# A change to a kernel

A Trainium2 kernel in raw Bass. Each change is traced through the code before it is run; then its result is given, and at the end why.

## The inputs

From the reference program:

~~~python
D_MODEL = 1024
BATCH = 1
SEQ = 256
DEPTH = 2
N_MIXERS = 4
Q_BLOCK = 128
GATHER_CHUNK = 16
MAX_POS_OFFSET = 4096
MLA_HEADS = 8
MLA_NOPE = 128
MLA_ROPE = 64
MLA_V = 128
MLA_Q_RANK = 256
MLA_KV_RANK = 256
ROPE_BASE = 10000.0
MOBA_HEADS = 8
MOBA_HD = 128
MOBA_BLOCK = 256
MOBA_TOPK = 3
NSA_HEADS = 8
NSA_GROUPS = 2
NSA_HD = 128
NSA_CMP_LEN = 32
NSA_CMP_STRIDE = 16
NSA_SEL_BLOCK = 64
NSA_SEL_TOPN = 16
NSA_WINDOW = 512
NSA_FORCE_BONUS = 100.0
SB_HEADS = 8
SB_HD = 128
D_FF = 2816
CONV_W = 3
LN_EPS = 1e-5
RMS_EPS = 1e-6
NEG = -1e30
TINY = 1e-30
DEEPNORM_ALPHA = (2 * DEPTH) ** 0.25
DEEPNORM_BETA = (8 * DEPTH) ** -0.25
HEAD_DIM = 64
A_Q_HEADS = 8
A_KV_HEADS = 2
A_GROUP = A_Q_HEADS // A_KV_HEADS
WINDOW = 128
BLOCK = 128
B_HEADS = 8
A_WIDTH = A_Q_HEADS * HEAD_DIM
A_KV_WIDTH = A_KV_HEADS * HEAD_DIM
B_WIDTH = B_HEADS * HEAD_DIM
ATTN_WIDTH = A_WIDTH + B_WIDTH
ATTN_IN = sum(ATTN_SPLITS)
REL_BUCKETS = 32
REL_MAX_EXACT = 16
REL_MAX_DIST = 128
LRU_BLOCKS = 8
def setup_inputs(seed=0):
    out = dict(first_inputs(seed))
    for name, value in second_inputs(seed + 1).items():
        if name != "x":
            out[name + "_2"] = value
    return out
def setup_inputs(seed=0):
    import zlib
    import numpy as np
    out = dict(_drawn_inputs(seed))
    spreads = {}
    factors = {'ffn_conv_b': 8.0,
     'mla_q_norm': 8.0,
     'mla_kv_norm': 8.0,
     'rel_bias_2': 8.0,
     'norm_g_2': 7.186,
     'ada_b_2': 3.603,
     'attn_sinks_2': 64.0,
     'attn_b_f_2': 4.105,
     'lru_conv_b_2': 6.17,
     'lru_w_a_2': 3.219,
     'lru_b_a_2': 64.0,
     'lru_b_x_2': 33.728}
    for name, (base, spread) in spreads.items():
        noise = np.random.default_rng([zlib.crc32(name.encode()), seed]).standard_normal(out[name].shape)
        drawn = base * np.exp(spread * noise) if base else spread * noise
        out[name] = __import__('jax').numpy.asarray(drawn.astype(out[name].dtype))
    for name, factor in factors.items():
        out[name] = (out[name] * factor).astype(out[name].dtype)
    return out
~~~

## The kernel

This version passes the check below. Parts that the changes do not touch are left out, as marked.

~~~python
from contextlib import ExitStack
import numpy as np
import concourse.bass as bass
from concourse import mybir
P = 128
D = 1024
KT = D // P
S = 256
QB = S // P
DFF = 2816
FT = DFF // P
FI = FT // 2
HEADS = 8
NOPE, ROPE, VD = 128, 64, 128
MLA_RANK = 256
HD2 = 64
CONV2 = 4
BUCKETS, EXACT, MAXDIST = 32, 16, 128
ALPHA = 4.0 ** 0.25
LN_EPS, RMS_EPS = 1e-5, 1e-6
NEG = -1e30
CAUSAL = P + S
LRU_C = 8.0
MAGIC = 1.5 * 2.0 ** 23
_a = np.float32(np.floor(2 * np.pi * 2 ** 8) / 2 ** 8)
_b = np.float32(np.floor((2 * np.pi - float(_a)) * 2 ** 19) / 2 ** 19)
TURN = [float(_a), float(_b), float(np.float32(2 * np.pi - float(_a) - float(_b)))]
PI_DOWN = float(np.nextafter(np.float32(np.pi), np.float32(0)))
ALU = mybir.AluOpType
ACT = mybir.ActivationFunctionType
AX = mybir.AxisListType
# ... lines 32 to 34 left out
RAW = 3
UNITS = 6
UL = 1024
AHEAD = UNITS - 1
MODRAW = 2
LRU_EARLY = 1
SD = 3
SKEW = 8
TAIL = 3
VZ = 10
C_ID, C_SWAP32, C_SWAP64, C_DUP, C_DUPS = (i * P for i in range(5))
C_MASK = 5 * P
C_COL = C_MASK + CAUSAL
C_SELF, C_SEL1 = C_COL + 6, C_COL + 14
C_BUCKET = C_COL + 22
C_END = C_BUCKET + 2 * S
PB = [
# ... lines 52 to 91 left out
    def cols(key, src, n0, n=256, copies=1):
        out.append((key, [(src[:, n0:n0 + n].rearrange("(k p) c -> p k c", p=P), i * n) for i in range(copies)],
                    n * copies))
    def rows2(name, src):
        for m in range(4):
            out.append(((name, m), [(src[m * 256:(m + 1) * 256, :].rearrange("(k p) c -> p k c", p=P), 0)], D))
    def ffn(i):
        for it in range(FI + 1):
            if it < FI:
                cols(("ffa", i, it), w["ffn_w_in"][i], it * 256)
                cols(("ffb", i, it), w["ffn_w_in"][i], DFF + it * 256)
            if it:
                src = w["ffn_w_out"][i][(it - 1) * 256:it * 256, :]
                out.append((("ffo", i, it - 1), [(src.rearrange("(k p) c -> p k c", p=P), 0)], 1024))
# ... lines 106 to 153 left out
    def rows(g, parts):
        for k in range(KT):
            out.append((g, k, [(src[k * P:(k + 1) * P, a:b], at) for src, a, b, at in parts]))
# ... lines 157 to 172 left out
def build(nc, w, consts, out):
# ... lines 174 to 179 left out
    NG = 1 + max(g for g, _, _ in mods)
    NU = 2 * len(chunks)
    def unit0(*key):
        return 2 * chunk_of[key]
    landed, count = [], [0] * RAW
    for n, (_, parts, _) in enumerate(chunks):
        count[n % RAW] += 16 * len(parts)
        landed.append(count[n % RAW])
    early = range(MODRAW, MODRAW + RAW + 1)
    mod_slot = [n % MODRAW for n in range(len(mods))]
    mod_landed, count = [], [0] * MODRAW
    for n, (_, _, parts) in enumerate(mods):
        if n in early:
            mod_landed.append(16)
        else:
            count[mod_slot[n]] += 16 * len(parts)
            mod_landed.append(count[mod_slot[n]])
    with ExitStack() as ctx:
        def sb(name, shape, dt=F32):
            return ctx.enter_context(nc.sbuf_tensor(name, shape, dt))
        sems = {}
        def sem(name):
            if name not in sems:
                sems[name] = ctx.enter_context(nc.semaphore(name))
            return sems[name]
# ... lines 205 to 207 left out
        w_lo = sb("w_lo", [P, UNITS, UL], F32R)
        h_hi = sb("h_hi", [P, KT * S], F32R)
        h_lo = sb("h_lo", [P, KT * S], F32R)
        o_hi = sb("o_hi", [P, KT * S], F32R)
        o_lo = sb("o_lo", [P, KT * S], F32R)
        x = sb("x", [P, QB * D])
# ... lines 214 to 235 left out
        ebias = nc.dram_tensor("ebias", [8, SKEW, CAUSAL], F32, kind="Internal").ap()
        bank = [ctx.enter_context(nc.psum_tensor(f"bank{i}", [P, 512], F32)) for i in range(8)]
        def tiles(t, a, b):
            return t[:, a * S:b * S]
        def grid(ap, n):
            return ap.rearrange("p (n s) -> p n s", n=n)
        def row_times(ap, n):
            return ap.rearrange("p (n s) -> p n s", n=1).broadcast_to([P, n, S])
        def head_cols(t, n):
            return t[:, n * CAUSAL:(n + 1) * CAUSAL]
        def const(at, n=1):
            return cst[:, at:at + n]
        def vtile(t, n, a=0, b=P):
            return vv[:, (t * 12 + n) * P + a:(t * 12 + n) * P + b]
# ... lines 250 to 268 left out
        def xrows(t, h=None):
            return x[:, t * D:(t + 1) * D] if h is None else x[:, t * D + 512 * h:t * D + 512 * h + 512]
        def qrows(t, h):
            return qz[:, t * D + 512 * h:t * D + 512 * h + 512]
# ... lines 273 to 279 left out
        N_SUM, N_SQ, N_PIVOT, N_MEAN, N_DIFF, N_ND, N_OFF, N_STD, N_R, N_NB = 0, 2, 4, 5, 6, 7, 8, 9, 10, 11
        N_DUMMY, N_EPS = 20, 21
        turn_index = {n: i for i, n in enumerate(sorted((0, 1, 2, 4, 5)))}
        def nst(t, a, n=1):
            return nstat[:, 24 * t + a:24 * t + a + n]
        norm_src = {0: "x", 1: "x", 2: "x", 4: "q", 5: "q"}
        norm_h = {0: 1, 1: 2, 2: 3, 4: 4, 5: 5}
        norm_projection = {0: 0, 1: 1, 2: 2, 4: 3, 5: 4}
        def stage(name, n):
            return sem(name + ("_rows" if n == 4 else ""))
        def order(n):
            return 0 if n == 4 else n - (n > 4)
        def h_slot(m):
            return bank[4 + m // 2][:, (m % 2) * S:(m % 2 + 1) * S]
# ... lines 294 to 302 left out
        def unit_ap(ring, u):
            n = u // 2
            half_len = length[n] // 2
            return ring[:, (u % UNITS) * UL:(u % UNITS) * UL + half_len]
        w_hi_f, w_lo_f = w_hi[:, :, :].rearrange("p a b -> p (a b)"), w_lo[:, :, :].rearrange("p a b -> p (a b)")
        def hi(u):
            return unit_ap(w_hi_f, u)
        def lo(u):
            return unit_ap(w_lo_f, u)
        def raw_unit(u):
            n = u // 2
            half_len = length[n] // 2
            return raw[:, n % RAW, (u % 2) * half_len:(u % 2 + 1) * half_len]
        HEAD = {"mla": 0, "moba": 8, "swa": 16, "fgt": 24}
        SCALE = {"mla": (NOPE + ROPE) ** -0.5, "moba": 128 ** -0.5, "swa": HD2 ** -0.5, "fgt": HD2 ** -0.5}
# ... lines 318 to 322 left out
        def early_slot(n):
            return raw[:, n - MODRAW, :] if n < MODRAW + RAW else vv[:, 0:2048]
# ... lines 325 to 362 left out
        N_PARAM = sum(len(rows) for rows in PB) - 2
# ... lines 364 to 366 left out
            def modulation(a, b):
                for n in range(a, b):
                    slot = mod_slot[n]
                    if n > MODRAW:
                        last = n - MODRAW if n - MODRAW not in early else slot
                        pool.wait_ge(sem("mod_summed"), last + 1)
                    for src, at in mods[n][2]:
                        pool.dma_start(modraw[:, slot, at:at + src.shape[1]], src).then_inc(
                            sem(f"mod_in{slot}"), 16)
# ... lines 376 to 383 left out
            def alibi_table(h):
                if h >= 2:
                    pool.wait_ge(sem("shifted"), 8 + h - 1)
                pool.tensor_scalar(alibi[h % 2], dist, -(2.0 ** -(h + 1)) / SCALE["moba"], None,
                                   ALU.mult).then_inc(sem("alibi"), 1)
# ... lines 389 to 415 left out
        def _(pe):
            fold_n = [0]
            def start_unit(u):
                pe.wait_ge(sem("w_hi_ready"), u + 1)
                pe.wait_ge(sem("w_lo_ready"), u + 1)
            def feature_product(dst, u, cut, a_hi, a_lo, first, last):
                pe.matmul(dst, cut(hi(u)), a_hi, start=first, stop=False, skip_group_check=True)
                pe.matmul(dst, cut(hi(u)), a_lo, start=False, stop=False, skip_group_check=True)
                return pe.matmul(dst, cut(lo(u)), a_hi, start=False, stop=last, skip_group_check=True)
            def token_product(dst, u, cut, a_hi, a_lo, first, last):
                pe.matmul(dst, a_hi, cut(hi(u)), start=first, stop=False, skip_group_check=True)
                pe.matmul(dst, a_hi, cut(lo(u)), start=False, stop=False, skip_group_check=True)
                return pe.matmul(dst, a_lo, cut(hi(u)), start=False, stop=last, skip_group_check=True)
            def columns_chunk(key, dst, a, width=256, e=None, heads=None):
                u0 = unit0(*key)
                step = min(width, P)
                for u in (u0, u0 + 1):
                    start_unit(u)
                    for k in range(4):
                        kt = 4 * (u - u0) + k
                        if e is not None:
                            pe.wait_ge(sem("h_ready"), 8 * e + kt + 1)
                        if heads is not None:
                            pe.wait_ge(sem("o_ready"), heads[kt])
                        for f in range(width // step):
                            at = k * width + f * step
                            ins = feature_product(dst[0:step, f * S:(f + 1) * S], u,
                                                  lambda r: r[:, at:at + step], tiles(a[0], kt, kt + 1),
                                                  tiles(a[1], kt, kt + 1), kt == 0 and f == 0, kt == KT - 1)
                    if u == u0:
                        ins.then_inc(sem("w_used"), 1)
                return ins
            def end_chunk(ins):
                ins.then_inc(sem("w_used"), 1)
            def turn(key):
                n = turn_of[key]
                if n >= 4:
                    pe.wait_ge(sem("turn_read"), n - 3)
                return bank[n % 4]
            def fold(g, b, parts=range(4)):
                pe.wait_ge(sem("mod_summed"), mod_end[g])
                for part in parts[:mod_width[g] // (4 * P)]:
                    n = fold_n[0]
                    if n >= 2:
                        pe.wait_ge(sem("fold_summed"), n - 1)
                    if part in row_parts.get(g, ()):
                        ins = pe.matmul(bank[b[n % 2]][:, :], ones[:, :], modacc[g][:, part * 512:part * 512 + 512],
                                        start=True, stop=True)
                    else:
                        for i in range(4):
                            at = (4 * part + i) * P
                            ins = pe.transpose(bank[b[n % 2]][:, i * P:(i + 1) * P], modacc[g][:, at:at + P], ident)
                    ins.then_inc(sem("fold_turned"), 1)
                    fold_n[0] += 1
            def norm_turns(n):
                src = x if norm_src[n] == "x" else qz
                i = turn_index[n]
                for t in range(2):
                    for m in range(KT):
                        if m % 4 == 0:
                            if t and m == 0:
                                pe.wait_ge(sem("xn_dve"), i + 1)
                            else:
                                pe.wait_ge(sem("xn_act"), 3 * i + 1 + (2 if t else m // 4))
                        if t == 0 and m % 2 == 0:
                            pe.wait_ge(sem("acc_read"), 4 * norm_projection[n] + m // 2 + 1)
                        ins = pe.transpose(h_slot(m)[:, t * P:(t + 1) * P], src[:, t * D + m * P:t * D + (m + 1) * P],
                                           ident)
                        if t and m % 2:
                            ins.then_inc(sem("xn_turned"), 1)
            def attention(kind, scores, value, pair):
                h0 = HEAD[kind]
                for t in range(HEADS + 3):
                    if t < HEADS:
                        g = h0 + t
                        if t >= 2:
                            pe.wait_ge(sem("shifted"), g - 1)
                        b = bank[t % 2]
                        ops = scores(t)
                        for i, (q, k) in enumerate(ops):
                            pe.matmul(b[:, 0:P], q[:, 0:P], k[:, 0:P], start=i == 0, stop=i == len(ops) - 1,
                                      skip_group_check=True)
                        for i, (q, k) in enumerate(ops):
                            ins = pe.matmul(b[:, P:CAUSAL], q[:, P:S], k[:, 0:S], start=False,
                                            stop=i == len(ops) - 1, skip_group_check=True)
                        ins.then_inc(sem("scores"), 1)
                    if 2 <= t < HEADS + 2:
                        g = h0 + t - 2
                        pe.wait_ge(sem("prob_ready"), g + 1)
                        if t >= 4:
                            pe.wait_ge(sem("probT_ready"), g - 1)
                        b = bank[2 + t % 2]
                        for i in range(3):
                            ins = pe.transpose(b[:, i * P:(i + 1) * P],
                                               prob[:, (g % SD) * CAUSAL + i * P:(g % SD) * CAUSAL + (i + 1) * P],
                                               ident)
                        ins.then_inc(sem("prob_turned"), 1)
                    if t >= 3:
                        h = t - 3
                        g = h0 + h
                        pe.wait_ge(sem("probT_ready"), g + 1)
                        n = (h // 2 if pair else h)
                        if n >= 2 and not (pair and h % 2):
                            pe.wait_ge(sem("pair_read" if pair else "o_ready"), outs0[kind] + n - 1)
                        dst = bank[(4, 7)[n % 2]][:, 0:S]
                        pt = head_cols(probT, g % 2)
                        first = not (pair and h % 2)
                        pe.matmul(dst, value(h, 0), pt[:, 0:S], start=first, stop=False, skip_group_check=True)
                        ins = pe.matmul(dst[:, P:S], value(h, 1), pt[:, S:CAUSAL], start=False, stop=True,
                                        skip_group_check=True)
                        ins.then_inc(sem("head_out"), 1)
            outs0 = {"mla": 0, "moba": 8, "swa": 0, "fgt": 4}
# ... lines 528 to 530 left out
            def row_block(u, a, k, t, h, first, last):
                return token_product(bank[4 + 2 * t + h][:, :], u, lambda r: r[:, 512 * h:512 * h + 512],
                                     a[0][:, k * S + t * P:k * S + (t + 1) * P],
                                     a[1][:, k * S + t * P:k * S + (t + 1) * P], first, last)
            BLOCKS = [(0, 0), (0, 1), (1, 0), (1, 1)]
            def out_projection(name, g=None, parts=range(4)):
                u0 = unit0(name, 0)
                ready = heads[name]
                for kt in range(KT - TAIL):
                    start_unit(u0 + kt)
                    pe.wait_ge(sem("o_ready"), ready[kt])
                    for t, h in ((0, 1), (1, 0), (0, 0), (1, 1)) if kt == 0 else BLOCKS:
                        if kt == 0 and name in ("mla_o", "moba_o") and t == h:
                            pe.wait_ge(sem("o_ready"), ready[6 + t])
                        ins = row_block(u0 + kt, (o_hi, o_lo), kt, t, h, kt == 0, False)
                    ins.then_inc(sem("w_used"), 1)
                if g is not None:
# ... lines 548 to 551 left out
                for t, h in BLOCKS:
                    for kt in range(KT - TAIL, KT):
                        ins = row_block(u0 + kt, (o_hi, o_lo), kt, t, h, False, kt == KT - 1)
                        if (t, h) == BLOCKS[-1] and kt < KT - 1:
                            ins.then_inc(sem("w_used"), 1)
                    ins.then_inc(sem("w_used" if (t, h) == BLOCKS[-1] else "acc_done"), 1)
            def ffn(l):
                for i in range(FI + 1):
                    n = l * FI + i
                    if i < FI:
                        if n:
                            pe.wait_ge(sem("ff_conv"), 2 * n)
                        end_chunk(columns_chunk(("ffa", l, i), bank[0], (h_hi, h_lo),
                                                e=None if i else (1, 3)[l]))
                        if n:
                            pe.wait_ge(sem("ff_gated"), n)
                        end_chunk(columns_chunk(("ffb", l, i), bank[1], (h_hi, h_lo)))
                    if l == 0 and i == FI - 3:
                        fold(3, (2, 3))
# ... lines 571 to 574 left out
                    if i:
# ... lines 576 to 578 left out
                        if i < FI:
                            for u in (u0, u0 + 1):
                                start_unit(u)
                                deferred = i == FI - 1 and u > u0
                                for t, h in BLOCKS[:3] if deferred else BLOCKS:
                                    ins = row_block(u, (o_hi, o_lo), slot(u), t, h, i == 1 and u == u0, False)
                                if not deferred:
                                    ins.then_inc(sem("w_used"), 1)
                        else:
                            for u in (u0, u0 + 1):
                                start_unit(u)
                            for t, h in BLOCKS[:3]:
                                for u in (u0, u0 + 1):
                                    ins = row_block(u, (o_hi, o_lo), slot(u), t, h, False, u > u0)
                                ins.then_inc(sem("acc_done"), 1)
                            held = 2 * ((n - 2) % 2) + 1
                            row_block(unit0("ffo", l, FI - 2) + 1, (o_hi, o_lo), held, 1, 1, False, False).then_inc(sem("w_used"), 1)
                            row_block(u0, (o_hi, o_lo), slot(u0), 1, 1, False, False).then_inc(sem("w_used"), 1)
                            row_block(u0 + 1, (o_hi, o_lo), slot(u0 + 1), 1, 1, False, True).then_inc(sem("w_used"), 1)
            pe.wait_ge(sem("ident_in"), 16)
            pe.wait_ge(sem("c_in"), 32)
# ... lines 600 to 622 left out
            for j in range(2):
                end_chunk(columns_chunk(("mla_in", j), bank[j], (h_hi, h_lo), e=None if j else 0))
            pe.wait_ge(sem("fold_summed"), 4)
            pe.wait_ge(sem("bias_row"), 1)
            for j in range(2):
                if j:
                    end_chunk(columns_chunk(("mla_in", 2), bank[2], (h_hi, h_lo), 64))
                pe.wait_ge(sem("c_squared"), j + 1)
                if j:
# ... lines 632 to 642 left out
            for j in range(2):
# ... lines 644 to 647 left out
                for u in (u0, u0 + 1):
                    start_unit(u)
                    kt = u - u0
                    a = tiles(o_hi, kt, kt + 1), tiles(o_lo, kt, kt + 1)
                    for h in range(4):
                        feature_product(bank[5 + h // 2][:, (h % 2) * S:(h % 2 + 1) * S], u,
# ... lines 654 to 674 left out
                for u in (u0, u0 + 1):
                    start_unit(u)
                    kt = u - u0
                    a = tiles(o_hi, 2 + kt, 3 + kt), tiles(o_lo, 2 + kt, 3 + kt)
                    for h in range(4):
                        feature_product(bank[h // 2][:, (h % 2) * S:(h % 2 + 1) * S], u,
# ... lines 681 to 702 left out
            for i in range(8):
                end_chunk(columns_chunk(("moba_in", i), turn(("moba_in", i)), (h_hi, h_lo), e=None if i else 2))
                if i >= 6:
                    fold(5, (5, 6), (0, 1) if i == 6 else (2, 3))
            def token_chunk(key):
                b = turn(key)
                u0 = unit0(*key)
                for u in (u0, u0 + 1):
                    start_unit(u)
                    for k in range(4):
                        kt = 4 * (u - u0) + k
                        for t in range(2):
                            at = kt * S + t * P
                            ins = token_product(b[:, t * S:(t + 1) * S], u, lambda r: r[:, k * 256:(k + 1) * 256],
                                                h_hi[:, at:at + P], h_lo[:, at:at + P], kt == 0 and t == 0,
                                                kt == KT - 1)
                    if u == u0:
# ... lines 720 to 731 left out
            key = ("a_kv", 0)
            end_chunk(columns_chunk(key, turn(key), (h_hi, h_lo), e=4))
            key = ("f", 0)
            end_chunk(columns_chunk(key, turn(key), (h_hi, h_lo), 16))
            fold(8, (5, 6))
            for name in ("a_q", "b_q"):
                for m in range(2):
                    end_chunk(columns_chunk((name, m), turn((name, m)), (h_hi, h_lo)))
            pe.wait_ge(sem("turn_read"), turn_of[("a_kv", 0)] + 1)
            pe.matmul(bank[4][:, 0:S], const(C_SWAP64, P), tiles(kk, 8, 9), start=True, stop=True)
# ... lines 742 to 745 left out
            for m in range(2):
                end_chunk(columns_chunk(("b_k", m), turn(("b_k", m)), (h_hi, h_lo)))
            for m in range(2):
                token_chunk(("b_v", m))
# ... lines 750 to 763 left out
            for m in range(4):
                key = ("a_gate", m)
                end_chunk(columns_chunk(key, turn(key), (h_hi, h_lo)))
            pe.wait_ge(sem("turn_read"), turn_of[("a_gate", 1)] + 1)
            fold(9, (2, 3))
            out_projection("attn_o")
            norm_turns(5)
            for m in range(4):
                key = ("xr", m)
                end_chunk(columns_chunk(key, turn(key), (h_hi, h_lo), e=None if m else 5))
            for m in range(LRU_EARLY):
                key = ("l_gate", m)
                end_chunk(columns_chunk(key, turn(key), (h_hi, h_lo)))
            pe.wait_ge(sem("turn_read"), turn_of[("l_gate", LRU_EARLY - 1)] + 1)
            for i, name in enumerate(("w_a", "w_x")):
                u0 = unit0(name, 0)
                for u in (u0, u0 + 1):
                    start_unit(u)
                    for k in range(4):
# ... lines 783 to 785 left out
                        ins = feature_product(bank[4 * i + n // 2][:, (n % 2) * S:(n % 2 + 1) * S], u,
                                              lambda r: r[:, k * P:(k + 1) * P], tiles(o_hi, n, n + 1),
                                              tiles(o_lo, n, n + 1), True, True)
                    ins.then_inc(sem("w_used"), 1)
            pe.wait_ge(sem("rg_read"), 8)
            for m in range(LRU_EARLY, 4):
                key = ("l_gate", m)
                end_chunk(columns_chunk(key, turn(key), (h_hi, h_lo)))
            pe.wait_ge(sem("rg_read"), 16)
            out_projection("lru_o", 10)
        @block.scalar
        def _(act):
            nxt = [0]
            def ahead(u):
                while nxt[0] <= min(u, NU - 1):
                    v = nxt[0]
                    if v % 2 == 0:
                        act.wait_ge(sem(f"w_in{v // 2 % RAW}"), landed[v // 2])
                    if v >= UNITS:
                        act.wait_ge(sem("w_used"), v - UNITS + 1)
                    act.activation(hi(v), raw_unit(v), ACT.Copy).then_inc(sem("w_hi_ready"), 1)
                    nxt[0] += 1
            def product(*key):
                u = unit0(*key) + 1
                ahead(u + AHEAD)
                act.wait_ge(sem("w_used"), u + 1)
            def h_high(e, m, src):
                act.activation(tiles(h_hi, m, m + 1), tiles(src, m, m + 1), ACT.Identity,
                               bias=lncol[:, 16 * e + 8 + m:16 * e + 9 + m],
                               scale=lncol[:, 16 * e + m:16 * e + m + 1]).then_inc(sem("h_hi_ready"), 1)
            def gate_bias(p):
                act.dma_start(grow[:, :], gate_row[p].broadcast_to([P, D])).then_inc(sem("grow_in"), 16)
            def ln_rows(n):
                act.dma_start(gain_row[n], w["ln_g"][n // 2, n % 2:n % 2 + 1, :].broadcast_to([P, D])).then_inc(
                    sem("rows_in"), 16)
                act.dma_start(offset_row[n], w["ln_b"][n // 2, n % 2:n % 2 + 1, :].broadcast_to([P, D])).then_inc(
                    sem("rows_in"), 16)
            def sqrt_table():
                act.activation(nst(0, N_DUMMY), ones[:, 0:1], ACT.Sqrt)
            def squares(n, t, h, centre=False):
                if centre:
                    ins = act.activation(qrows(t, h), xrows(t, h), ACT.Square, bias=nst(t, N_PIVOT),
                                         accum_out=nst(t, N_SQ + h))
                else:
                    ins = act.activation(qrows(t, h), xrows(t, h), ACT.Square, accum_out=nst(t, N_SQ + h))
                ins.then_inc(stage("squared", n), 1)
            def centred_squares(n, t, h):
                if h == 0:
                    act.wait_ge(sem("pivot"), 2 * n + t + 1)
                else:
                    act.wait_ge(sem("z_ready"), 4 * n + 2 * t + 2)
                squares(n, t, h, True)
            def root(n, t):
                act.wait_ge(stage("squared", n), 4 * order(n) + 2 * t + 2)
                act.wait_ge(stage("offset_ready", n), 2 * order(n) + t + 1)
                act.activation(nst(t, N_STD), nst(t, N_SQ + 1), ACT.Sqrt, bias=nst(t, N_OFF), scale=1.0 / D).then_inc(
                    stage("rooted", n), 1)
            def normed(n, t, h):
                act.wait_ge(stage("recip_ready", n), 2 * order(n) + t + 1)
                if norm_src[n] == "x":
                    ins = act.activation(xrows(t, h), xrows(t, h), ACT.Identity, bias=nst(t, N_NB), scale=nst(t, N_R))
                else:
                    ins = act.activation(qrows(t, h), xrows(t, h), ACT.Copy, scale=nst(t, N_R))
                ins.then_inc(sem("xn_act"), 1)
            def evict(n):
                e, i = norm_h[n], turn_index[n]
                def high(m):
                    act.wait_ge(sem("h_evicted"), 8 * i + m + 1)
                    act.activation(tiles(h_hi, m, m + 1), tiles(hf, m, m + 1), ACT.Copy).then_inc(
                        sem("h_hi_act"), 1)
                act.wait_ge(sem("coefs"), e + 1)
# ... lines 857 to 865 left out
            def layer_norm(n):
                centred_squares(n, 0, 0)
                centred_squares(n, 0, 1)
                root(n, 0)
                centred_squares(n, 1, 0)
                normed(n, 0, 0)
                normed(n, 0, 1)
                centred_squares(n, 1, 1)
                root(n, 1)
                normed(n, 1, 1)
                evict(n)
            def rms_squares(n, p, t):
                for h in range(2):
                    act.wait_ge(sem("z_ready"), 4 * p + 2 * t + h + 1)
                    squares(n, t, h)
            def rms_norm(n, p):
                rms_squares(n, p, 0)
                root(n, 0)
                if n == 5:
                    normed(n, 0, 0)
                    normed(n, 0, 1)
                rms_squares(n, p, 1)
                root(n, 1)
                if n == 5:
                    normed(n, 1, 1)
                    evict(n)
            def layer_then_rms_norm():
                def row_squares(t):
                    for h in range(2):
                        act.wait_ge(sem("x_full"), 2 * t + h + 1)
                        squares(4, t, h)
                centred_squares(3, 0, 0)
# ... lines 898 to 910 left out
            def attention(kind, pair, first_unit):
# ... lines 912 to 914 left out
                for t in range(HEADS + 3):
# ... lines 916 to 945 left out
                    if t >= 3:
                        h = t - 3
                        if not pair:
                            act.wait_ge(sem("head_out"), h0 + h + 1)
                            act.activation(tiles(o_hi, h, h + 1), bank[(4, 7)[h % 2]][:, 0:S],
                                           ACT.Copy).then_inc(sem("o_hi_ready"), 1)
                        elif h % 2:
# ... lines 953 to 956 left out
            def ffn(l):
                w2, cb = pcol[f"conv_w{l}"], pcol[f"conv_b{l}"]
                for i in range(FI):
# ... lines 960 to 974 left out
                    act.wait_ge(sem("ff_gated"), n + 1)
                    act.activation(tiles(o_hi, s, s + 2), tiles(gated, s, s + 2), ACT.Copy).then_inc(
                        sem("ff_g_hi"), 1)
                    if l == 1 and i == 5:
# ... lines 979 to 1031 left out
            for j in range(2):
                act.wait_ge(sem("c_full"), 2 * j + 2)
                act.activation(tiles(o_hi, 2 * j, 2 * j + 2), tiles(ranks, 2 * j, 2 * j + 2), ACT.Copy).then_inc(
                    sem("c_hi"), 1)
            act.wait_ge(sem("turned_angles"), 2)
# ... lines 1037 to 1064 left out
            def turned(key):
                product(*key)
                return bank[turn_of[key] % 4]
# ... lines 1068 to 1126 left out
            for m in range(4):
# ... lines 1128 to 1132 left out
                act.wait_ge(sem("head_gated"), m + 1)
                act.activation(tiles(o_hi, 2 * m, 2 * m + 2), tiles(of, 2 * m, 2 * m + 2), ACT.Copy).then_inc(
                    sem("o_hi_ready"), 1)
            sqrt_table()
# ... lines 1137 to 1139 left out
            for m in range(4):
# ... lines 1141 to 1150 left out
                act.wait_ge(sem("xc_full"), 2 * m + 2)
                act.activation(tiles(o_hi, 2 * m, 2 * m + 2), tiles(kk, 2 * m, 2 * m + 2), ACT.Copy).then_inc(
                    sem("xc_hi"), 1)
            for m in range(LRU_EARLY):
# ... lines 1155 to 1181 left out
            for m in range(4):
                act.wait_ge(sem("l_gated"), m + 1)
                act.activation(tiles(o_hi, 2 * m, 2 * m + 2), tiles(kk, 2 * m, 2 * m + 2), ACT.Copy).then_inc(
                    sem("o_hi_ready"), 1)
            sqrt_table()
# ... lines 1187 to 1189 left out
        def _(dve):
            nxt, mod_n, fold_n, chain = [0], [0], [0], [0]
            def link(ins):
                chain[0] += 1
                ins.then_inc(sem("vec_step"), 1)
                dve.wait_ge(sem("vec_step"), chain[0])
            def magnitude(dst, src):
                return dve.scalar_tensor_tensor(dst, src, -1.0, src, ALU.mult, ALU.max)
            def ahead(u):
                while nxt[0] <= min(u, NU - 1):
                    v = nxt[0]
                    dve.wait_ge(sem("w_hi_ready"), v + 1)
                    dve.tensor_tensor(lo(v), raw_unit(v), hi(v).bitcast(F32), ALU.subtract).then_inc(
                        sem("w_lo_ready"), 1)
                    nxt[0] += 1
            def product(*key):
                u = unit0(*key) + 1
                ahead(u + AHEAD)
                dve.wait_ge(sem("w_used"), u + 1)
# ... lines 1209 to 1211 left out
            gate_of = {1: 0, 3: 1, 5: 2, 6: 3, 8: 4, 10: 5}
            def modulate(count):
                for n in range(mod_n[0], mod_n[0] + count):
                    g, k, _ = mods[n]
                    width = mod_width[g]
# ... lines 1217 to 1223 left out
                            dve.wait_ge(sem("fold_turned"), parts_before[last_sum[g] + 1])
# ... lines 1225 to 1228 left out
                    ins.then_inc(sem("mod_summed"), 1)
                mod_n[0] += count
            def fold(g, b, parts=range(4)):
                width = mod_width[g] // (4 * P)
                rows = row_parts.get(g, ())
                for part in parts[:width]:
                    n = fold_n[0]
                    dve.wait_ge(sem("fold_turned"), n + 1)
                    src = bank[b[n % 2]][:, :]
                    if part in rows:
                        dve.wait_ge(sem("grow_in"), 16 * gate_of[g] + 16)
                        dst = grow[:, part % 2 * 512:part % 2 * 512 + 512]
                        dve.tensor_tensor(dst, src, dst, ALU.add).then_inc(sem("fold_summed"), 1)
                    else:
                        at = 16 * g + 4 * part
                        dve.tensor_reduce(modc[:, at:at + 4], src.rearrange("p (i c) -> p i c", i=4),
                                          AX.X, ALU.add).then_inc(sem("fold_summed"), 1)
                    fold_n[0] += 1
                own = [part for part in range(width) if part not in rows]
                if not own or own[-1] not in parts:
                    return
                dve.wait_ge(sem("fold_summed"), fold_n[0])
                name, r, n = fold_bias[g]
                at = 16 * g + 4 * own[0]
                link(dve.tensor_tensor(modc[:, at:at + n], modc[:, at:at + n], pcol[name][:, r:r + n], ALU.add))
            def mod8(g, half):
                return modc[:, 16 * g + 8 * half:16 * g + 8 * half + 8]
            def coefficients(e, shift, scale, gain=None, offset=None):
                cs, ct = lncol[:, 16 * e:16 * e + 8], lncol[:, 16 * e + 8:16 * e + 16]
                link(dve.tensor_scalar(cs, scale, 1.0, None, ALU.add))
                if offset is not None:
                    link(dve.tensor_tensor(ct, offset, cs, ALU.mult))
                    link(dve.tensor_tensor(ct, ct, shift, ALU.add))
                else:
                    link(dve.tensor_copy(ct, shift))
                if gain is not None:
                    link(dve.tensor_tensor(cs, cs, gain, ALU.mult))
                dve.nop().then_inc(sem("coefs"), 1)
            def h_full(e, m, src):
                dve.tensor_scalar(tiles(hf, m, m + 1), src, lncol[:, 16 * e + m:16 * e + m + 1],
                                  lncol[:, 16 * e + 8 + m:16 * e + 9 + m], ALU.mult, ALU.add).then_inc(
                                      sem("h_full"), 1)
            def h_low(e, m):
                dve.wait_ge(sem("h_full"), 8 * e + m + 1)
                dve.wait_ge(sem("h_hi_ready"), 8 * e + m + 1)
                dve.tensor_tensor(tiles(h_lo, m, m + 1), tiles(hf, m, m + 1),
                                  tiles(h_hi, m, m + 1).bitcast(F32), ALU.subtract).then_inc(sem("h_ready"), 1)
            def out_projection(name, after=lambda i: None):
                u0 = unit0(name, 0)
                for i in range(4):
                    ahead(min(u0 + 2 * i + 1 + AHEAD, u0 + KT - 1 + TAIL - 1))
                    after(i)
            def block_sum(p, b, layer):
                t, h = b // 2, b % 2
                if b == 0:
                    dve.wait_ge(sem("fold_summed"), fold_n[0])
                if b < 3:
                    dve.wait_ge(sem("acc_done"), 3 * p + b + 1)
# ... lines 1287 to 1289 left out
                dve.tensor_tensor(tmp, bank[4 + b][:, :], grow[:, 512 * h:512 * h + 512], ALU.mult).then_inc(
                    sem("acc_read"), 1)
                dve.wait_ge(sem("acc_read"), 4 * p + b + 1)
                if layer:
                    dve.scalar_tensor_tensor(xrows(t, h), xrows(t, h), ALPHA, tmp, ALU.mult, ALU.add,
# ... lines 1295 to 1297 left out
            def pivot(n, t):
                dve.wait_ge(sem("z_ready"), 4 * n + 2 * t + 1)
                dve.tensor_scalar(nst(t, N_PIVOT), nst(t, N_SUM), -2.0 / D, None, ALU.mult).then_inc(sem("pivot"), 1)
            def offset(n, t):
                dve.wait_ge(sem("z_ready"), 4 * n + 2 * t + 2)
                link(dve.tensor_scalar(nst(t, N_DIFF), nst(t, N_SUM + 1), nst(t, N_SUM), 1.0 / D, ALU.subtract,
                                       ALU.mult))
                link(dve.scalar_tensor_tensor(nst(t, N_ND), nst(t, N_DIFF), nst(t, N_DIFF), nst(0, N_EPS), ALU.mult,
                                              ALU.subtract))
                dve.wait_ge(stage("squared", n), 4 * order(n) + 2 * t + 1)
                dve.scalar_tensor_tensor(nst(t, N_OFF), nst(t, N_SQ), 1.0 / D, nst(t, N_ND), ALU.mult,
                                         ALU.subtract).then_inc(stage("offset_ready", n), 1)
                dve.tensor_scalar(nst(t, N_MEAN), nst(t, N_SUM), nst(t, N_SUM + 1), 1.0 / D, ALU.add, ALU.mult)
            def rms_offset(n, t):
                dve.wait_ge(stage("squared", n), 4 * order(n) + 2 * t + 1)
                dve.tensor_scalar(nst(t, N_OFF), nst(t, N_SQ), 1.0 / D, RMS_EPS, ALU.mult, ALU.add).then_inc(
                    stage("offset_ready", n), 1)
            def inverse(n, t):
                dve.wait_ge(stage("rooted", n), 2 * order(n) + t + 1)
                ins = dve.reciprocal(nst(t, N_R), nst(t, N_STD))
                if n < 3:
                    link(ins)
                    ins = dve.tensor_scalar(nst(t, N_NB), nst(t, N_MEAN), nst(t, N_R), -1.0, ALU.mult, ALU.mult)
                ins.then_inc(stage("recip_ready", n), 1)
                dve.wait_ge(stage("recip_ready", n), 2 * order(n) + t + 1)
            def low(n):
                i = turn_index[n]
                for m in range(KT):
                    if m == 4:
                        ahead(last_unit[norm_projection[n]] + TAIL)
                    dve.wait_ge(sem("h_evicted"), 8 * i + m + 1)
                    if m % 2 == 0:
                        link(dve.tensor_copy(tiles(h_hi, m, m + 1), tiles(hf, m, m + 1)))
                    else:
                        dve.wait_ge(sem("h_hi_act"), 4 * i + m // 2 + 1)
                    dve.tensor_tensor(tiles(h_lo, m, m + 1), tiles(hf, m, m + 1),
                                      tiles(h_hi, m, m + 1).bitcast(F32), ALU.subtract).then_inc(sem("h_ready"), 1)
            def layer_norm(n):
                block_sum(n, 0, True)
# ... lines 1337 to 1348 left out
            def update(n, step):
                t = step % 2
                dve.wait_ge(sem("rows_in"), 32 * n + 32)
                if step < 2:
                    link(dve.tensor_tensor(xrows(t), xrows(t), gain_row[n], ALU.mult))
                else:
                    ins = dve.tensor_tensor(xrows(t), xrows(t), offset_row[n], ALU.add)
                    if t:
                        ins.then_inc(sem("x_updated"), 1)
                        dve.wait_ge(sem("x_updated"), n + 1)
                    else:
                        link(ins)
            def rms_norm(n, p):
                block_sum(p, 0, False)
                block_sum(p, 1, False)
                rms_offset(n, 0)
                block_sum(p, 2, False)
                inverse(n, 0)
                block_sum(p, 3, False)
                rms_offset(n, 1)
                inverse(n, 1)
            def layer_then_rms_norm():
                def centered(t):
                    dve.wait_ge(sem("squared"), 12 + 2 * t + 2)
                    for h in range(2):
                        link(dve.scalar_tensor_tensor(xrows(t, h), xrows(t, h), nst(t, N_MEAN),
                                                      gain_row[3][:, 512 * h:512 * h + 512], ALU.subtract, ALU.mult))
                def finished(t):
                    for h in range(2):
                        dve.scalar_tensor_tensor(xrows(t, h), xrows(t, h), nst(t, N_R),
                                                 offset_row[3][:, 512 * h:512 * h + 512], ALU.mult,
                                                 ALU.add).then_inc(sem("x_full"), 1)
                dve.wait_ge(sem("rows_in"), 128)
                block_sum(3, 0, True)
# ... lines 1383 to 1398 left out
                inverse(4, 1)
                dve.wait_ge(sem("x_full"), 4)
                dve.tensor_scalar(qrows(1, 0), xrows(1, 0), nst(1, N_R), None, ALU.mult).then_inc(sem("xn_dve"), 1)
                dve.nop().then_inc(sem("x_updated"), 1)
                low(4)
            def attention(kind, pair, first_unit, mod_steps, bias_of):
                h0 = HEAD[kind]
                ahead(first_unit + AHEAD)
                for t in range(HEADS + 4):
# ... lines 1408 to 1439 left out
                    if t >= 4 and not pair:
                        h = t - 4
                        dve.wait_ge(sem("o_hi_ready"), h0 + h + 1)
                        dve.tensor_tensor(tiles(o_lo, h, h + 1), bank[(4, 7)[h % 2]][:, 0:S],
                                          tiles(o_hi, h, h + 1).bitcast(F32), ALU.subtract).then_inc(
                                              sem("o_ready"), 1)
                    if t in mod_steps:
                        modulate(1)
            def entry(l):
                if l == 0:
                    coefficients(2, mod8(4, 0), mod8(4, 1), pcol["ln_g"][:, 8:16], pcol["ln_b"][:, 8:16])
                else:
                    coefficients(4, mod8(7, 0), mod8(7, 1), pcol["norm_g"][:, 0:8])
            def ffn(l):
                w01 = pcol[f"conv_w{l}"]
                for i in range(FI):
# ... lines 1456 to 1475 left out
                    dve.tensor_tensor(tiles(o_lo, s, s + 2), tiles(gated, s, s + 2),
                                      tiles(o_hi, s, s + 2).bitcast(F32), ALU.subtract).then_inc(
                                          sem("ff_g_ready"), 1)
                    if i < 4:
# ... lines 1480 to 1490 left out
            def log1p(dst, e, t):
                a, b = t
                link(dve.tensor_scalar(a, e, 2.0, None, ALU.add))
                link(dve.reciprocal(a, a))
                link(dve.tensor_tensor(dst, e, a, ALU.mult))
                link(dve.tensor_tensor(a, dst, dst, ALU.mult))
                link(dve.tensor_scalar(b, a, 1.0 / 15, None, ALU.mult))
                for i in (13, 11, 9, 7, 5, 3):
                    link(dve.scalar_tensor_tensor(b, b, 1.0 / i, a, ALU.add, ALU.mult))
                link(dve.scalar_tensor_tensor(dst, b, 1.0, dst, ALU.add, ALU.mult))
            def angles(dst, quarter):
                link(dve.tensor_scalar(turns, angle, 1 / (2 * np.pi), quarter, ALU.mult, ALU.add))
                link(dve.tensor_scalar(turns, turns, MAGIC, None, ALU.add))
                link(dve.tensor_scalar(turns, turns, -MAGIC, None, ALU.add))
                src = angle
                for part in TURN:
                    link(dve.scalar_tensor_tensor(dst, turns, -part, src, ALU.mult, ALU.add))
                    src = dst
                link(dve.tensor_scalar(dst, dst, quarter * 2 * np.pi, PI_DOWN, ALU.add, ALU.min))
                dve.tensor_scalar(dst, dst, -PI_DOWN, None, ALU.max).then_inc(sem("turned_angles"), 1)
# ... lines 1511 to 1546 left out
            for j in range(2):
                dve.wait_ge(sem("c_hi"), j + 1)
                dve.tensor_tensor(tiles(o_lo, 2 * j, 2 * j + 2), tiles(ranks, 2 * j, 2 * j + 2),
                                  tiles(o_hi, 2 * j, 2 * j + 2).bitcast(F32), ALU.subtract).then_inc(
                                      sem("c_ready"), 1)
            modulate(1)
# ... lines 1553 to 1583 left out
            def after_mla(i):
                if i < 2:
                    modulate(2)
                if i == 2:
                    fold(2, (0, 1))
                    coefficients(1, mod8(1, 1), mod8(2, 0), pcol["ln_g"][:, 0:8], pcol["ln_b"][:, 0:8])
# ... lines 1590 to 1603 left out
            def after_moba(i):
                if i < 3:
                    modulate(1)
                if i == 2:
                    fold(6, (0, 1), (0, 1))
                    coefficients(3, mod8(5, 1), mod8(6, 0), pcol["ln_g"][:, 16:24], pcol["ln_b"][:, 16:24])
# ... lines 1610 to 1666 left out
            link(dve.tensor_scalar(lam8, small[:, 80:88], -LRU_C, None, ALU.mult))
            def o_low(src, m, count):
                dve.wait_ge(sem("o_hi_ready"), count + m + 1)
                dve.tensor_tensor(tiles(o_lo, 2 * m, 2 * m + 2), tiles(src, 2 * m, 2 * m + 2),
                                  tiles(o_hi, 2 * m, 2 * m + 2).bitcast(F32), ALU.subtract).then_inc(
                                      sem("o_ready"), 1)
            for m in range(5):
# ... lines 1674 to 1686 left out
            def after_attention(i):
                if i < 2:
                    modulate(2)
# ... lines 1690 to 1694 left out
            def xc_low(m):
                dve.wait_ge(sem("xc_hi"), m + 1)
                dve.tensor_tensor(tiles(o_lo, 2 * m, 2 * m + 2), tiles(kk, 2 * m, 2 * m + 2),
                                  tiles(o_hi, 2 * m, 2 * m + 2).bitcast(F32), ALU.subtract).then_inc(
                                      sem("xc_ready"), 1)
            for m in range(4):
# ... lines 1701 to 1762 left out
INPUTS = ["x", "c", "positions", "mod_w", "mod_b", "ln_g", "ln_b", "ffn_w_in", "ffn_conv_w", "ffn_conv_b",
# ... lines 1764 to 1767 left out
def kernel(**inputs):
# ... lines 1769 to 1772 left out
    for name in INPUTS:
        a = np.ascontiguousarray(inputs[name])
        arrays[f"in_{name}"] = a
        w[name] = nc.dram_tensor(f"in_{name}", a.shape, mybir.dt.from_np(a.dtype), kind="ExternalInput").ap()
    table = constants()
    arrays["in_constants"] = table
    consts = nc.dram_tensor("in_constants", table.shape, F32, kind="ExternalInput").ap()
    out = nc.dram_tensor("out_x", (1, S, D), F32, kind="ExternalOutput").ap()
# ... lines 1781 to 1784 left out
~~~

## The check

Each version is built for the chip and then run in the instruction-level simulator with its race detector on. The run must end, and the outputs must be finite and agree with the reference within bounds. A version can fail by a data race, a semaphore race, a deadlock, NaN or inf, wrong values, a read of memory that it has not written, or a refusal by the build. The simulator fills memory that was never written with NaN and refuses most reads of bytes that still belong to an earlier tile.

## Change 1, to the kernel above

~~~diff
--- before.py
+++ after.py
@@ -467,10 +467,29 @@
                             ins = pe.transpose(bank[b[n % 2]][:, i * P:(i + 1) * P], modacc[g][:, at:at + P], ident)
                     ins.then_inc(sem("fold_turned"), 1)
                     fold_n[0] += 1
+            def keep_busy(count):
+                for _ in range(count):
+                    pe.matmul(bank[0][:, 0:S], o_hi[:, 0:P], tiles(h_hi, 0, 1), start=True, stop=True,
+                              skip_group_check=True)
             def norm_turns(n):
                 src = x if norm_src[n] == "x" else qz
-                i = turn_index[n]
+                i, p = turn_index[n], norm_projection[n]
+                keep_busy(5)
+                pe.wait_ge(sem("acc_read"), 4 * p + 3)
+                keep_busy(5)
+                pe.wait_ge(sem("acc_read"), 4 * p + 4)
+                keep_busy(5)
+                if n == 4:
+                    pe.wait_ge(sem("x_full"), 1)
+                    keep_busy(8)
+                    pe.wait_ge(sem("x_full"), 3)
+                    keep_busy(8)
                 for t in range(2):
+                    if t:
+                        pe.wait_ge(stage("offset_ready", n), 2 * order(n) + 2)
+                        keep_busy(5)
+                        pe.wait_ge(stage("rooted", n), 2 * order(n) + 2)
+                        keep_busy(5)
                     for m in range(KT):
                         if m % 4 == 0:
                             if t and m == 0:
~~~

### Trace

1. The diff in order.
   - `keep_busy(count)`: new PE matmuls writing `bank[0][:, 0:S]`, with `o_hi[:, 0:P]` stationary and `tiles(h_hi, 0, 1)` moving.
   - `norm_turns` head: `p = norm_projection[n]`; `keep_busy(5)` before any wait; `acc_read` waits at 4p+3 and 4p+4, each followed by five matmuls.
   - For n == 4: `x_full` waits at 1 and 3, each followed by eight matmuls.
   - Before t = 1: waits on `offset_ready` and `rooted` (through `stage`), each followed by five matmuls.

2. Legality. `o_hi` and `h_hi` are both F32R, the same pairing `feature_product` uses. The stationary is 128 columns, the moving 256, and the output 256 fp32 columns, inside one 2 KiB bank. TensorE writes only PSUM, as here. Nothing is allocated. The operands are legal.

3. Were the operands written? Norm 0 follows the mla projection. `h_hi` tile 0 was written for `columns_chunk(("mla_in", j), ..., e=0)`, which waits on `h_ready`. `o_hi` tile 0 was read by the projection after `o_ready`. Both are initialised at the first call, and PE has waited for those writers.

4. Can a later writer of `h_hi` or `o_hi` overtake a dummy read? For norm n, the h tiles are evicted from the banks that the transposes fill, and `xn_turned` is incremented only at `if t and m % 2`, after every `keep_busy` of that call. The Trainium skill's PSUM and TensorE pages state that matmuls complete in program order, so that increment also covers the earlier dummy reads. The wait in `evict` on `xn_turned` is left out; the printed `high(m)` waits on `h_evicted`. `o_hi` is next written from products of the following layer, such as `ff_gated` or `xc_full`, whose inputs are PE chunks issued later. No overwrite is visible.

5. Do the new waits form a cycle? `acc_read` reaches 4p+4 through four `block_sum` calls fed by `acc_done` and `w_used`, all incremented before `norm_turns`. `offset_ready` for t = 1 needs `squared` from ACT, and `rooted` needs `offset_ready`. In ACT `layer_norm`, `root(n, 1)` comes before `evict(n)`; in DVE `rms_norm`, all of it comes before `low`. For n == 4, `stage` gives `offset_ready_rows` and `rooted_rows` with target 2*0+2 = 2, two increments from t = 0 and 1. `x_full` gets four increments in `finished`, so 1 and 3 are reachable. None of these producers waits on `xn_turned` in the printed lines. No cycle appears.

6. Bank 0 at norms 1 and 4, after an ffn. Its last write is the `ffa` chunk for i = FI-1 = 10, and the final projection consumes gated data derived from it. Part of the ffn is left out, but the dependency conv, gate, `o_hi`, product points to that read being over. Folds there go to banks 2 and 3 in the printed line.

7. Bank 0 at norm 5. `a_gate` chunks rotate through `bank[n % 4]`. Their reads feed `head_gated`, then `o_hi_ready` and `o_ready`, which `out_projection("attn_o")` waits for. That call has g = None, and the printed `fold(9, (2, 3))` names banks 2 and 3. Closed as far as printed.

8. Bank 0 at norm 0. Attention scores end with head 6 in bank 0 and head 7 in bank 1. PE waits for `prob_ready` of both heads before turning their probabilities, so the score reads are over.

9. The fold beside the mla projection is different. DVE runs `fold(2, (0, 1))` in `after_mla(2)`, after `modulate(2)` at i = 0 and i = 1. Its source is `src = bank[b[n % 2]][:, :]`. Two consecutive parts therefore use banks 0 and 1, whatever the parity of n. PE's fold sits under `if g is not None:`, whose body is left out, between the first KT-TAIL = 5 steps and the tail.

10. Does PE learn that DVE has read bank 0? PE's own wait in `fold` is `fold_summed >= n - 1` before part n, which covers parts up to n-2. With parts n0 and n0+1, it never covers either of these two. One of them is in bank 0. After the last part PE only increments `fold_turned`.

11. Could the tail supply the order through `w_lo_ready`? The tail units are u0+5 to u0+7. DVE calls `ahead(min(u0 + 2i + 1 + 5, u0 + 9))` before `after(i)`: u0+6 at i = 0, u0+8 at i = 1, u0+9 at i = 2. So `lo(u0+7)` is made before the i = 2 callback, and a tail wait on it says nothing about that fold. `o_ready` for these tiles came from attention, also earlier. The tail products write banks 4 to 7 and increment `w_used` and `acc_done`; neither makes PE wait on DVE.

12. What held bank 0 before the change? After `norm_turns`, ffn's first `ffa` chunk writes bank 0 after `h_ready`, which DVE produces in `low`, well after its fold. The norm's transposes write only banks 4 to 7. The first `keep_busy(5)` now sits ahead of every `acc_read` wait. In `block_sum`, DVE does wait on `fold_summed` at b == 0 before incrementing `acc_read`, but that helps only dummies placed after an `acc_read` wait. The first five have none.

13. Is elapsed time a substitute? Between the fold and the first dummy PE issues 4 × 3 × 3 = 36 tail matmuls, so the tensor_reduce of bank 0 may normally be finished. That is no semaphore order. The PSUM page asks for a guard by bank × quadrant, and TensorE writing a bank while VectorE reads it is a collision. Here both touch all four quadrants and columns 0 to 255.

14. Norm 2 looks the same: `after_moba(2)` runs `fold(6, (0, 1), (0, 1))`, two parts in banks 0 and 1, followed by an unguarded `keep_busy(5)`.

15. Weighing. Operands, waits and later overwrites close. The remaining fault is the first `keep_busy(5)` of norm 0 writing bank 0 with nothing ordering it after DVE's fold read, unless an unprinted line waits on `fold_summed`. The printed waits give no such order, so a race report on PSUM bank 0 is expected first.

Verdict before the run: it fails with a data race (chance of passing: 17 in 100).

### Result

The version failed with a data race.

~~~text
PsumBankConflict: PSUM bank conflict (core 0): PE WRITE(bank0) and the earlier DVE READ(bank0) both use PSUM bank 0, partitions 0-31, and nothing orders them: the earlier instruction is DVE instruction #179 and engine PE is only synchronized with DVE instructions through #177.
Prior Instruction I-9087 : DVE TensorReduce wait:S[fold_turned]>=9 out=[dt.float32@modc_set+32:[[176, 128], [1, 4]]] in=[dt.float32@bank0_set:[[512, 128], [128, 4], [1, 128]]] op=AluOpType.add axis=AxisListType.X  update:S[fold_summed]++1
Current Instruction I-1189 :  PE Matmult out=[dt.float32@bank0_set:[[512, 128], [1, 256]]] in=[dt.float32r@h_hi_set:[[2048, 128], [1, 256]], dt.float32r@o_hi_set:[[2048, 128], [1, 128]]] start_tensor_calc=True stop_tensor_calc=True tile_size=(128, 128) tile_position=(0, 0) 
~~~

## Trying a fix

Steps 9 to 15 found this fault: DVE #179, the `fold_turned >= 9` reduce, reads bank 0; PE, synchronized only through #177, writes it in the first `keep_busy(5)`. A `fold_summed` wait at `norm_turns`' head guards both fold parts and also covers norm 2's `fold(6, ...)`.

~~~diff
--- before.py
+++ after.py
@@ -475,4 +475,5 @@
                 src = x if norm_src[n] == "x" else qz
                 i, p = turn_index[n], norm_projection[n]
+                pe.wait_ge(sem("fold_summed"), fold_n[0])
                 keep_busy(5)
                 pe.wait_ge(sem("acc_read"), 4 * p + 3)
~~~

PE's `fold_n[0]` counts every part it has turned, and DVE adds one to `fold_summed` per part, so the wait covers #179 and the part beside it. The new risk is a deadlock if a left-out DVE fold comes only after `low`; the printed folds feed gates or coefficients needed earlier, so this is unlikely. A second unordered reader of bank 0, in left-out ACT or DVE lines, is the larger risk. Chance of passing: 83 in 100.

The patched version passed the check.

The pass confirms that waiting for `fold_summed` to reach `fold_n[0]` orders the reported read before the first filler, and the check found no second fault. It cures the fault, though the patched version was not run on a chip. It gives up letting the first five fillers overlap the remaining fold reads, bank 1's included. Norm 2 passes through the same line, not tested alone. The forecast's remark on left-out DVE folds was a guess.

## Why change 1 failed

The deciding rule is the PSUM one in the Trainium skill: guard by bank and quadrant. An overlap on a chip raises a collision error, and the colliding read mostly gets wrong data. Whether the two instructions overlap there is not run.

In the passing kernel, the next bank 0 write was the ffn's first chunk, behind `h_ready`, which DVE produces after its fold.

The trace in hindsight. Steps 9 to 12 decided it, and they hold.

Step 9 relied on PE fold lines that are left out; the message shows that PE had turned the part before this read, but not where in the projection it did so. Steps 4 and 6 to 8 leaned on left-out lines. Step 5 did too, since DVE's `layer_norm` for norms 0 to 2 is mostly unprinted. The pass of the patched version settles the doubts about steps 4 to 8 for that version in the simulator.

Step 14's second place, norm 2, was not reached in the failing run.

To carry over. When a TensorE write is added on a PSUM bank that looks idle, find the last read or write by each other engine in the quadrants of the bank that it touches, and check that a wait PE has already passed covers that access. A double-buffered producer that waits only before it reuses a buffer leaves the last two reads uncovered.
